# A change to a kernel

A Trainium2 kernel in raw Bass. Each change is traced through the code before it is run; then its result is given, and at the end why.

## The inputs

From the reference program:

~~~python
D_MODEL = 2048
BATCH = 1
SEQ = 256
DEPTH = 2
CHUNK = 64
EPS = 1e-6
M_HEADS = 8
M_DV = D_MODEL // 2 // M_HEADS
M_DK = M_DV // 2
M_CONV = 4
G_HEADS = 4
G_DV = D_MODEL // 2 // G_HEADS
G_DK = G_DV // 2
G_RANK = 16
G_TAU = 16.0
S5_GROUP = 16
S5_GROUPS = D_MODEL // S5_GROUP
S5_STATE = 64
D_FF = ((8 * D_MODEL) // 3 + 127) // 128 * 128
FFN_CONV = 3
M_QK = M_HEADS * M_DK
M_V = M_HEADS * M_DV
G_QK = G_HEADS * G_DK
G_V = G_HEADS * G_DV
SPLITS = (M_QK, M_QK, M_V, M_V, M_HEADS, M_HEADS, G_QK, G_QK, G_V, G_V, G_RANK)
SPLIT_IDX = tuple(np.cumsum(SPLITS)[:-1].tolist())
IN_WIDTH = sum(SPLITS)
MIX_WIDTH = M_V + G_V
N_EVEN = (DEPTH + 1) // 2
N_ODD = DEPTH // 2
kernel_name = "hybrid_mlstm_gla_s5_streaming_encoder"
~~~

The reference program's inputs, by name, type and shape:

~~~text
x: float32 [1, 256, 2048]
norm_mix: float32 [2, 2048]
norm_ffn: float32 [2, 2048]
ffn_w_up: float32 [2, 2048, 11008]
ffn_conv_w: float32 [2, 3, 11008]
ffn_conv_b: float32 [2, 11008]
ffn_w_down: float32 [2, 5504, 2048]
norm_final: float32 [2048]
w_in: float32 [1, 2048, 6176]
m_conv_w: float32 [1, 4, 1024]
m_conv_b: float32 [1, 1024]
m_b_igate: float32 [1, 8]
m_b_fgate: float32 [1, 8]
m_head_norm: float32 [1, 1024]
g_w_gate: float32 [1, 16, 512]
g_b_gate: float32 [1, 512]
g_head_norm: float32 [1, 1024]
w_out: float32 [1, 2048, 2048]
s5_lambda_re: float32 [1, 128, 64]
s5_lambda_im: float32 [1, 128, 64]
s5_log_dt: float32 [1, 128]
s5_b_re: float32 [1, 128, 64, 16]
s5_b_im: float32 [1, 128, 64, 16]
s5_c_re: float32 [1, 128, 16, 64]
s5_c_im: float32 [1, 128, 16, 64]
s5_d: float32 [1, 2048]
s5_w_glu: float32 [1, 2048, 2048]
s5_b_glu: float32 [1, 2048]
~~~

## The kernel

This version passes the check below. Parts that the changes do not touch are left out, as marked.

~~~python
import math
from contextlib import ExitStack, contextmanager
import concourse.bass as bass
from concourse import mybir
P = 128
D = 2048
L = 256
KT = D // P
FF = ((8 * D) // 3 + P - 1) // P * P
FT = FF // P
EPS = 1e-6
M_HEADS, M_DV, M_DK = 8, 128, 64
G_HEADS, G_DV, G_DK, G_RANK, G_TAU = 4, 256, 128, 16, 16.0
HEADS = M_HEADS + G_HEADS
M_W = M_DV + 1
HEAD_SLOTS = {3: ("g0",), 4: ("g1", "m0"), 5: ("g2", "m1"), 6: ("g3", "m2"), 7: ("m3",), 8: ("m4",), 9: ("m5",),
              10: ("m6",), 11: ("m7",)}
HEAD_ORDER = [x for k in HEAD_SLOTS for x in HEAD_SLOTS[k]]
TURN_ORDER = (0, 2, 3, 1)
LOW_ROWS = 32
GATED_ORDER = (0, 1, 2, 3, 8, 9, 10, 11, 12, 4, 5, 6, 7, 13, 14, 15)
MIX_ORDER = (0, 2, 1, 3)
AHEAD_FROM = 12
S5_P, S5_N = 16, 64
S5_G = D // S5_P
PAIRS = S5_G // 2
T5 = 4
# ... lines 28 to 34 stand in the diff
RING = 4
LEAD = 2
LEAD_DN = 3
DOWN_BLOCKS = [8, 7, 7, 7, 7, 7]
ROT_FREE = 19
XA = 8
IN_TILES = 49
B_IN, B_OUT = 0, 2 * IN_TILES
B_UP0 = B_OUT + 2 * KT
B_DN0 = B_UP0 + 4 * FT
B_GLU = B_DN0 + 6 * KT
B_UP1 = B_GLU + 2 * KT
B_DN1 = B_UP1 + 4 * FT
B_END = B_DN1 + 6 * KT
V_GROUPS, V_BLOCKS = 4, 8
Q_OUT = IN_TILES - KT
Q_UP0 = Q_OUT + KT
Q_DN0 = Q_UP0 + 2 * FT
Q_GLU = Q_DN0 + KT
Q_UP1 = Q_GLU + KT
Q_DN1 = Q_UP1 + 2 * FT
N_UP0 = Q_OUT - 1
N_GLU = N_UP0 + 2 * FT
# ... lines 58 to 60 left out
for _name, _n in (("g_mix0", KT), ("g_ffn0", KT), ("g_mix1", KT), ("g_ffn1", KT), ("g_final", KT),
                  ("up0", FT * 8), ("up1", FT * 8), ("mconv", 8 * 5), ("b_i", 1), ("b_f", 1),
# ... lines 63 to 68 left out
class Chain:
    def __init__(self, eng, sem):
        self.eng, self.sem, self.n, self.off = eng, sem, 0, 0
# ... lines 72 to 76 left out
    def loop(self, start, end, per):
        n0 = self.n
        with self.eng.Fori(start, end) as i:
# ... lines 80 to 83 left out
def hybrid_encoder(nc, t, out):
    f32, f32r, i32, u32 = mybir.dt.float32, mybir.dt.float32r, mybir.dt.int32, mybir.dt.uint32
    ACT, ALU = mybir.ActivationFunctionType, mybir.AluOpType
    V, A, G, TE = nc.vector, nc.scalar, nc.gpsimd, nc.tensor
    MUL, ADD, SUB, MAX, MIN = ALU.mult, ALU.add, ALU.subtract, ALU.max, ALU.min
    ctx = ExitStack()
    with ctx:
        def sem(name):
            return ctx.enter_context(nc.semaphore(name))
# ... lines 93 to 101 left out
        hi = sb("hi", [P, RING, BW], f32r)
        lo = sb("lo", [P, RING, BW], f32r)
# ... lines 104 to 119 left out
        ones = sb("ones", [P, P])
        pick = sb("pick", [P, 24], f32r)
        ssq = sb("ssq", [P, L])
        root_t, rstd_t = sb("root_t", [P, L // P]), sb("rstd_t", [P, L // P])
        sqt = sb("sqt", [P, L])
        rstd = sb("rstd", [P, L])
        sqt_root = sb("sqt_root", [P, L])
        ut = sb("ut", [P, 2, 4, L])
        th = sb("th", [P, 2, L])
# ... lines 129 to 153 left out
        with ExitStack() as phase:
            aa = ph("aa", [P, FT, 2, L], f32r)
# ... lines 156 to 175 left out
        psum = [ctx.enter_context(nc.psum_tensor(f"bank{i}", [P, 512], f32)) for i in range(8)]
        acc = psum[0:2]
        pb = psum[2:8]
        def col(name, j=0, n=P):
            return par[0:n, COLS[name] + j:COLS[name] + j + 1]
        ones_l = ones[:, 0:1].broadcast_to([P, L])
# ... lines 182 to 187 left out
        bd = th[:, :, :].rearrange("p a b -> p (a b)").rearrange("p (s m d c) -> p s m d c", s=2, m=4, d=2)
# ... lines 189 to 205 left out
        def num_bank(j):
            return pb[4 + j % 2]
# ... lines 208 to 211 left out
        def turn_bank(k):
            return pb[{0: 0, 2: 2, 3: 4, 1: 0}[k // 4] + k % 4 // 2]
# ... lines 214 to 218 left out
        by_sin = [acc[1 - o][:, :].rearrange("p (a m c) -> p a m c", a=2, m=4) for o in range(2)]
        rdat = lowt[:, :, :].rearrange("p s (m c) -> p s m c", m=4)
        states = pb[2:6]
        rr5, rr5_first = rstd[:, 0:C5], pb[1][:, 0:C5]
# ... lines 223 to 227 left out
                          ).then_inc(ys_in[x], 16)
        def window(s):
            return k_win[:, s, 0:T5 * S5_P * T5].rearrange("p (j c r) -> p j c r", j=T5, c=S5_P)
        def tiles(x, k0, k1):
            return x[:, k0:k1, :].rearrange("p k (j c) -> p j k c", j=T5)
        z5 = nt[:, 2:8, :].rearrange("p a b -> p (a b)").rearrange("p (n m) -> p n m", m=PAIRS)
        z = lambda n: z5[:, n, :]
        lam = nt[:, 8, 0:3 * PAIRS].rearrange("p (a m) -> p a m", a=3)
        zv_all = nt[:, 9:16, :].rearrange("p a b -> p (a b)").rearrange("p (n v m) -> p n v m", v=2, m=PAIRS)
        zv = lambda n: zv_all[:, n - 6, :, :]
        MAGIC = 1.5 * 2.0 ** 23
        logits_new = sem("logits_new")
        params_in, gate_in, s5_in = sem("params_in"), sem("gate_in"), sem("s5_in")
        x_in = [sem(f"x_in{q}") for q in range(4)]
# ... lines 242 to 248 stand in the diff
        act_chain, dve_chain, pool_chain = sem("act_chain"), sem("dve_chain"), sem("pool_chain")
        ssq_ready, norm_sum, norm_root = sem("ssq_ready"), sem("norm_sum"), sem("norm_root")
        last_square = sem("last_square")
        norm_diag, norm_wide = sem("norm_diag"), sem("norm_wide")
        xh_new, xl_new = sem("xh_new"), sem("xl_new")
        poly_new = sem("poly_new")
        gains_in, gl_new, qk_scaled, sum_scaled = sem("gains_in"), sem("gl_new"), sem("qk_scaled"), sem("sum_scaled")
        tanh_done = sem("tanh_done")
        qk_tap = sem("qk_tap")
        scaled_new, tap_new = sem("scaled_new"), sem("tap_new")
        a_new, ah_new, al_new = sem("a_new"), sem("ah_new"), sem("al_new")
        fin_gain = sem("fin_gain")
        fin_new, out_sem = sem("fin_new"), sem("out_sem")
        s5_kt_new, s5_kt_turned = sem("s5_kt_new"), sem("s5_kt_turned")
# ... lines 263 to 289 left out
        u_st_new, u_or_new, pe_turn = sem("u_st_new"), sem("u_or_new"), sem("pe_turn")
        ys_in = [sem(f"ys_in{x}") for x in range(len(Y_PARTS))]
        glh_new, gll_new = sem("glh_new"), sem("gll_new")
        def place(b0, n, j):
            return (b0 + j) % RING, (b0 + j) // RING + 1, n // RING
        def act_split(a, b0, n, i, js):
            for j in js:
                s, first, per = place(b0, n, j)
                a.wait_ge(raw_full[s], 16 * first + 16 * per * i)
                if b0 + j >= RING or not isinstance(i, int):
                    a.wait_ge(block_used, b0 + j - RING + 1 + n * i)
                A.activation(hi[:, s, :], raw[:, s, :], ACT.Copy).then_inc(hi_done, 1)
        def dve_split(v, b0, n, i, js):
            for j in js:
                s, _, _ = place(b0, n, j)
# ... lines 305 to 311 stand in the diff
            k, total = 0, sum(blocks)
            for m, nk in enumerate(blocks):
                s, _, _ = place(b0, n, j0 + m)
                p.wait_ge(lo_done, b0 + j0 + m + 1 + n * i)
                ready(k + nk)
                for x in range(nk):
# ... lines 318 to 324 stand in the diff
                        TE.matmul(bank[:, L:], lo[:, s, w], x2(k)[:, 0, :], start=False, stop=False)
# ... lines 326 to 331 stand in the diff
            A.activation(lowt[:, q % 2, :], acc[q % 2][:, L:], ACT.Copy, **kw).then_inc(low_done, 1)
        def joined(v, q, low):
            v.wait_ge(low_done, low)
            return V.tensor_tensor(sumt[:, q % 2, :], acc[q % 2][:, 0:L], lowt[:, q % 2, :], ADD)
        def pool_squares(g, chain, n, q0, new=tile_read):
            g.wait_ge(new, q0 + 1)
            chain(G.tensor_tensor(ssq[:, :], h[:, 0, :], h[:, 0, :], MUL))
            for i in range(1, KT - 1):
                g.wait_ge(new, q0 + 1 + i)
                chain(G.tensor_tensor(sqt[:, :], h[:, i, :], h[:, i, :], MUL))
                ins = G.tensor_tensor(ssq[:, :], ssq[:, :], sqt[:, :], ADD)
                if i < KT - 2:
                    chain(ins)
            ins.then_inc(ssq_ready, 1)
# ... lines 346 to 355 stand in the diff
            TE.matmul(pb[5][:, L:], ones[:, :], rstd[:, :], start=True, stop=True).then_inc(norm_wide, 1)
        def act_norm(a, n):
            a.wait_ge(norm_sum, n)
            A.activation(root_t[:, :], pb[5][:, 0:L // P], ACT.Sqrt, bias=col("eps"),
                         scale=1.0 / D).then_inc(norm_root, 1)
        def dve_last_square(v, done, value):
            v.wait_ge(done, value)
            V.tensor_tensor(sqt_root[:, :], h[:, KT - 1, :], h[:, KT - 1, :], MUL).then_inc(last_square, 1)
        def dve_norm(v, chain, n):
            dve_diag(v, chain, n)
            dve_spread(v, n)
        def dve_diag(v, chain, n):
            v.wait_ge(norm_root, n)
            chain(V.reciprocal(rstd_t[:, :], root_t[:, :]))
# ... lines 370 to 390 left out
        def _(sp):
# ... lines 392 to 396 left out
            def fetch(b0, n, i, j, src, width):
                s, _, _ = place(b0, n, j)
                if b0 + j >= RING or not isinstance(i, int):
                    sp.wait_ge(lo_done, b0 + j - RING + 1 + n * i)
                sp.dma_start(raw[:, s, 0:width], src).then_inc(raw_full[s], 16)
            def fetch_columns(name, b0, blocks, base=0):
                w = t[name]
                for j in range(4):
                    fetch(b0, 4, 0, j, w[base + j, :, :], BW)
                with sp.Fori(1, blocks // 4) as i:
                    for j in range(4):
                        fetch(b0, 4, i, j, w[base + 4 * i + j, :, :], BW)
                for j in range(blocks // 4 * 4, blocks):
                    fetch(b0, 4, 0, j, w[base + j, :, :], BW)
            def fetch_down(name, b0, before=None, start=0):
                w = t[name]
                def pair(i):
                    for m in range(2):
# ... lines 415 to 418 left out
                        for j, nk in enumerate(DOWN_BLOCKS):
                            fetch(b0, 12, i, 6 * m + j, w[2 * i + m, :, k * P:(k + nk) * P], nk * P)
                            k += nk
# ... lines 422 to 425 left out
                with sp.Fori(start, KT // 2) as i:
# ... lines 427 to 448 left out
            fetch_columns("up0", B_UP0, 4 * FT)
# ... lines 450 to 482 left out
            def freed(groups):
                sp.wait_ge(block_used, B_GLU - len(DOWN_BLOCKS) + groups)
# ... lines 485 to 528 left out
            with sp.Fori(2, KT // 2) as i:
                for j in range(4):
                    fetch(B_GLU, 4, i, j, w[4 * i + j, :, :], BW)
            fetch_columns("up1", B_UP1, 4 * FT)
            fetch_down("down1", B_DN1)
            for q, (k0, k1) in enumerate(OUT_PARTS):
                sp.wait_ge(fin_new, q + 1)
                sp.dma_start(out[:, k0:k1, :], fin[:, k0:k1, :]).then_inc(out_sem, 16)
            sp.wait_ge(out_sem, 16 * len(OUT_PARTS))
        @block.gpsimd
        def _(g):
# ... lines 540 to 543 left out
            G.memset(ones[:, :], 1.0).then_inc(consts_ready, 1)
# ... lines 545 to 710 left out
            for i in range(KT - 1):
                g.wait_ge(tile_read, Q_OUT + 1 + i)
                chain(G.tensor_tensor(sqt[:, :], h[:, i, :], h[:, i, :], MUL))
                if i == 0:
                    chain(G.tensor_scalar(ssq[:, :], sqt[:, :], 1.0, None, MUL))
                else:
                    ins = G.tensor_tensor(ssq[:, :], ssq[:, :], sqt[:, :], ADD)
# ... lines 718 to 729 left out
            g.wait_ge(block_used, B_DN0)
# ... lines 731 to 734 left out
            g.wait_ge(al_new, FT)
            chain(G.memset(bd[:, :, :, :, :], 0.0))
            chain(G.memset(ssq[:, :], 0.0))
# ... lines 738 to 765 left out
            def tile_squares(kt):
                g.wait_ge(tile_read, Q_DN0 + 1 + kt)
                x = h[:, kt, :]
                chain(G.tensor_tensor(sqt[:, :], x, x, MUL))
                ins = G.tensor_tensor(ssq[:, :], ssq[:, :], sqt[:, :], ADD)
# ... lines 771 to 810 left out
        def _(a):
# ... lines 812 to 818 left out
            A.activation(sqt_root[:, 0:1], ones[:, 0:1], ACT.Copy)
# ... lines 820 to 849 left out
            for x in range(G_HEADS):
                ins = A.activation(xk[:, 1, x, :], pb[x // 2][:, (x % 2) * L:(x % 2) * L + L], ACT.Identity,
# ... lines 852 to 885 left out
            with a.Fori(1, 4) as i:
                qk_tile(i, 0)
                qk_tile(i, 1)
            for i in range(8):
# ... lines 890 to 896 left out
                if i % 2 == 1:
                    g = i // 2
                    a.wait_ge(block_used, B_IN + 34 + V_BLOCKS * (g + 1))
                    bank = pb[5] if g % 2 == 0 else acc[1]
                    if g < 2:
                        ins = A.activation(m_vals[:, 1, 4 * g:4 * g + 4, 0:M_DV],
                                           bank[:, :].rearrange("p (m b) -> p m b", m=4), ACT.Copy,
                                           scale=rstd_t[:, 1:2])
                    else:
                        ins = A.activation(g_vals[:, 1, 4 * P * (g - 2):4 * P * (g - 1)], bank[:, :], ACT.Copy,
# ... lines 907 to 926 left out
            for k in range(16):
# ... lines 928 to 933 left out
                if k == 9:
                    a.wait_ge(dd_new, 1)
                    A.activation(head_roots[:, 0:4, :], head_sums[:, 0:4, :], ACT.Sqrt, scale=4.0 / M_DV)
                    A.activation(head_roots[:, 8:12, :], head_sums[:, 8:12, :], ACT.Sqrt, bias=col("eps4"),
# ... lines 938 to 942 left out
                if k == 12:
                    a.wait_ge(dd_new, 2)
                    A.activation(head_roots[:, 4:8, :], head_sums[:, 4:8, :], ACT.Sqrt,
                                 scale=4.0 / M_DV).then_inc(root_heads, 1)
                    A.activation(root_t[0:1, 0:1], ones[0:1, 0:1], ACT.Tanh)
# ... lines 948 to 954 left out
                A.activation(th[:, k % 2, :], sumt[:, (17 + k) % 2, :], ACT.Tanh,
# ... lines 956 to 958 left out
            gain_high(a, 0, 0, tile_read, Q_OUT + 1)
            def out_pair(i):
                act_split(a, B_OUT + LEAD, 4, i, range(2))
                gain_high(a, 0, 2 * i - 1, tile_read, Q_OUT + 2 * i)
                act_split(a, B_OUT + LEAD, 4, i, range(2, 4))
                gain_high(a, 0, 2 * i, tile_read, Q_OUT + 1 + 2 * i)
            with a.Fori(1, KT // 2) as i:
                out_pair(i)
            def ffn(b_up, b_dn, q_up, n, layer):
                act_split(a, b_up + LEAD, 4, 0, range(0, 1))
                gain_high(a, layer, KT - 1, *((tile_read, Q_OUT + KT) if layer == 0 else (glu_new, KT)))
                act_split(a, b_up + LEAD, 4, 0, range(1, 2))
                act_split(a, b_up + LEAD, 4, 0, range(2, 3))
                def first_tap(i, m, o):
                    a.wait_ge(scaled_new, 2 * layer * FT + 1 + m + 2 * i)
                    if not isinstance(i, int) or i > 0:
                        a.wait_ge(a_new, layer * FT + i)
# ... lines 976 to 979 left out
                def high(i, to, at):
                    a.wait_ge(a_new, layer * FT + i + 1)
                    A.activation(to[:, bass.ds(i - at, 1), 0, :], th[:, 1:2, :], ACT.Copy).then_inc(ah_new, 1)
                def up_pair(i, to, at, last=False):
# ... lines 984 to 989 left out
                    a.wait_ge(conv_new, 8 + 2 * layer * FT + 1 + 2 * i)
                    A.activation(th[:, 0, :], cg[:, :], ACT.Silu).then_inc(tanh_done, 1)
# ... lines 992 to 999 left out
                if layer == 0:
# ... lines 1001 to 1007 left out
                    with a.Fori(3, KT + 3) as i:
# ... lines 1009 to 1014 left out
                    with a.Fori(ROT_FREE, FT - 1) as i:
                        up_pair(i, aa, 0)
                else:
                    with a.Fori(1, XA) as i:
                        up_pair(i, aa, 0)
                    with a.Fori(XA, XA + KT) as i:
                        up_pair(i, xx, XA)
                    with a.Fori(XA + KT, FT - 1) as i:
                        up_pair(i, aa, 0)
                up_pair(FT - 1, aa, 0, last=True)
                if layer == 0:
                    down_and_store(0, 0)
                    down_and_store(0, 1)
                    with a.Fori(1, KT // 2 - 1) as i:
# ... lines 1029 to 1032 left out
                    A.activation(root_t[0:1, 0:1], ones[0:1, 0:1], ACT.Sqrt).then_inc(yg_pair, 1)
# ... lines 1034 to 1036 left out
                    A.activation(sqt_root[:, 0:C5], pb[5][:, 0:C5], ACT.Sqrt, bias=col("eps"),
                                 scale=1.0 / D).then_inc(norm_root, 1)
                    store_c(KT // 2 - 1, 1)
                    store_p_t(KT // 2 - 1, 1)
                else:
                    def final_gain(k):
                        a.wait_ge(tile_read, Q_DN1 + 1 + k)
                        A.activation(fin[:, bass.ds(k, 1), :], h[:, bass.ds(k, 1), :], ACT.Copy,
                                     scale=par[:, bass.ds(COLS["g_final"] + k, 1)]).then_inc(fin_gain, 1)
                    def down(i, m, end):
                        act_split(a, b_dn + LEAD_DN, 12, i, range(6 * m, 6 * m + 2))
                        if m == 1 or not (isinstance(i, int) and i == 0):
                            final_gain(2 * i + m - 1)
                        act_split(a, b_dn + LEAD_DN, 12, i, range(6 * m + 2, end))
                    down(0, 0, 6)
                    down(0, 1, 12)
                    with a.Fori(1, KT // 2 - 1) as i:
                        down(i, 0, 6)
# ... lines 1055 to 1060 stand in the diff
                a.wait_ge(s5_kt_new, kt + 1)
                a.dma_start(s5_c[kt, :, :], cp[:, s, :, :, :].rearrange("p a m n -> p (a m n)")
                            ).then_inc(s5_dma_c[s], 16)
            def gained(i, s):
                kt = 2 * i + s
                a.wait_ge(tile_read, Q_DN0 + 1 + kt)
                A.activation(us[:, :, bass.ds(kt, 1), :].squeeze(2),
                             h[:, bass.ds(kt, 1), :].squeeze(1).rearrange("p (c j) -> p j c", j=T5), ACT.Copy,
                             scale=par[:, bass.ds(COLS["g_mix1"] + kt, 1)]).then_inc(us_new, 1)
            def store_u(i):
                a.wait_ge(us_new, 2 * i + 2)
                if not (isinstance(i, int) and i == 0):
                    a.wait_ge(u_out, 16 * i)
                a.dma_start(u_dram[i, :, :].rearrange("p (j n) -> p j n", j=T5),
                            us[:, :, bass.ds(2 * i, 2), :].rearrange("p j k c -> p j (k c)")).then_inc(u_out, 16)
# ... lines 1076 to 1084 left out
            def store_p_t(i, s):
# ... lines 1086 to 1091 left out
                A.activation(pt_t.rearrange("p (w m n) -> p m w n", w=2, m=4),
                             pb[0][:, :].rearrange("p (m w n) -> p m w n", m=4, w=2), ACT.Copy)
                k = pb[2][:, 0:S5_P * T5].rearrange("p (c r) -> p c r", r=T5)
# ... lines 1095 to 1098 left out
                half = 4 * S5_N
                for part in range(2):
                    a.dma_start(s5_p[kt, :, half * part:half * (part + 1)].rearrange("(w x) n -> x w n", w=2),
# ... lines 1102 to 1109 left out
            def down_and_store(i, m):
                act_split(a, B_DN0 + LEAD_DN, 12, i, range(6 * m, 6 * m + 2))
# ... lines 1112 to 1116 left out
                act_split(a, B_DN0 + LEAD_DN, 12, i, range(6 * m + 2, 6 * m + 4))
# ... lines 1118 to 1122 left out
                act_split(a, B_DN0 + LEAD_DN, 12, i, range(6 * m + 4, 6 * m + (5 if glu_next else 6)))
# ... lines 1124 to 1131 left out
            def gelu(x):
                a.wait_ge(y_done, 2 * x + 2)
                A.activation(yg[:, x // 2, :, x % 2 * 2:x % 2 * 2 + 2, :],
                             pb[x % 2][:, :].rearrange("p (m k c) -> p m k c", m=4, k=2),
# ... lines 1136 to 1144 left out
            def gate(i, m, ahead=False):
# ... lines 1146 to 1148 left out
                a.wait_ge(tile_read, Q_GLU + 1 + m + 4 * i)
                A.activation(th[:, m % 2, :], sumt[:, (Q_GLU + m) % 2, :], ACT.Tanh, scale=0.5,
                             bias=hb_glu[:, bass.ds(4 * i + m, 1)]).then_inc(tanh_done, 1)
            def scaled_wait(kt):
                if kt < 4:
                    a.wait_ge(uk_new, 2)
                elif kt < 12:
# ... lines 1156 to 1209 left out
            with a.Fori(1, KT // 4 - 1) as i:
# ... lines 1211 to 1217 left out
        def _(v):
# ... lines 1219 to 1228 left out
            v.wait_ge(block_used, 2)
            V.tensor_scalar(rows[:, 0, :], acc[0][0:8, 0:L], 1.0, None, MUL)
            V.tensor_scalar(rows[:, 1, :], acc[0][32:40, 0:L], 1.0, None, MUL)
            V.tensor_scalar(glr, acc[0][64:80, 0:L], 1.0, None, MUL).then_inc(tile_read, 1)
# ... lines 1233 to 1244 left out
            def gqk_raw(n):
                v.wait_ge(low_done, 1 + n)
                V.scalar_tensor_tensor(gqk[:, n, :], acc[(1 + n) % 2][:, 0:L], col("gqk_scale", n),
                                       lowt[:, (1 + n) % 2, :], MUL, ADD).then_inc(tile_read, 1)
            def gqk_scaled(n0, n1):
                v.wait_ge(tile_read, 1 + n1)
# ... lines 1251 to 1260 left out
            V.tensor_tensor(ssq[:, :], x_sq[:, 0, 0, :], x_sq[:, 0, 1, :], ADD).then_inc(first_sum, 1)
# ... lines 1262 to 1268 left out
            chain(V.tensor_scalar(rw, pb[5][:, L:], 1.0, None, MUL))
# ... lines 1270 to 1305 left out
            def qk_whole(i, m):
                joined(v, 9 + m, 9 + m + 2 * i).then_inc(tile_read, 1)
                v.wait_ge(tile_read, 10 + m + 2 * i)
# ... lines 1309 to 1343 left out
            def value_half(g):
                v.wait_ge(block_used, B_IN + 34 + V_BLOCKS * (g + 1))
                bank = pb[4] if g % 2 == 0 else acc[0]
                if g < 2:
                    ins = V.tensor_scalar(m_vals[:, 0, 4 * g:4 * g + 4, 0:M_DV],
                                          bank[:, :].rearrange("p (m b) -> p m b", m=4), rstd_t[:, 0:1], None, MUL)
                else:
                    ins = V.tensor_scalar(g_vals[:, 0, 4 * P * (g - 2):4 * P * (g - 1)], bank[:, :], rstd_t[:, 0:1],
# ... lines 1352 to 1363 left out
            def gla_copy(m):
                v.wait_ge(gla_mm, m + 1)
                s = m % 2
                if m == 0:
                    V.tensor_scalar(at[:, :, 1, :], pb[0][:, :].rearrange("p (h t) -> p h t", h=4), 1.0,
# ... lines 1369 to 1374 left out
                for x in range(2):
                    ins = V.copy_predicated(at[:, 2 * x:2 * x + 2, 0::2, :],
                                            mask.unsqueeze(1).unsqueeze(1).broadcast_to([P, 2, 2, P]),
                                            pb[2 * s + x][:, :].rearrange("p (h a t) -> p h a t", h=2, a=2))
                ins.then_inc(gla_copied, 1)
            for i in range(8):
                dve_split(v, B_IN + 36, 4, i, range(0 if i > 0 else 2, 4))
                if i == 0:
                    v.wait_ge(a_turned, 1)
                    V.tensor_scalar(a_t[:, :, :], pb[3][:, 0:4 * M_HEADS].rearrange("p (a b) -> p a b", a=4),
# ... lines 1385 to 1390 left out
            def exponents(m):
                s = m % 2
                v.wait_ge(nm_bc, m + 1)
                V.tensor_scalar(xe[:, s, 0:2, :].rearrange("p a t -> p (a t)"), pb[s][:, 0:L],
                                a_t[:, 0, m:m + 1], 0.0, ADD, MIN)
                V.tensor_scalar(xe[:, s, 2, :], pb[s][:, P:L], a_t[:, 1, m:m + 1], 0.0, ADD,
                                MIN).then_inc(xe_new, 1)
            def weights(m):
# ... lines 1399 to 1403 left out
                V.scalar_tensor_tensor(st[:, s, :, :].rearrange("p a t -> p (a t)"), pb[2 + s][:, 0:384],
# ... lines 1405 to 1446 left out
            for k in range(16):
# ... lines 1448 to 1473 left out
                joined(v, 17 + k, 17 + k).then_inc(tile_read, 1)
                v.wait_ge(tile_read, 18 + k)
                x = sumt[:, (17 + k) % 2, :]
                V.tensor_tensor(x, x, rw, MUL).then_inc(sum_scaled, 1)
                if k == 13:
                    gated_rows(12, 13)
                    mix_low(0)
                if k >= 14:
                    gated_rows(k - 1, k)
                v.wait_ge(tanh_done, 8 + 1 + k)
                if k < M_HEADS:
                    V.tensor_scalar(gates[:, k, :], th[:, k % 2, :], 1.0, col("g_mhead", k), ADD, MUL).then_inc(gate_new, 1)
                else:
                    V.scalar_tensor_tensor(gates[:, k, :], th[:, k % 2, :], 1.0, sumt[:, (17 + k) % 2, :],
                                           ADD, MUL).then_inc(gate_new, 1)
            gated_rows(15, 16)
# ... lines 1490 to 1495 stand in the diff
                V.tensor_tensor(h[:, 2 * i + m, :], acc[(q0 + m) % 2][:, L:], h[:, 2 * i + m, :],
                                ADD).then_inc(tile_read, 1)
            residual_tile(0, 0, Q_OUT, B_OUT + 2)
            dve_split(v, B_OUT + LEAD, 4, 0, range(2, 4))
            gain_low(v, 0, 0)
            residual_tile(0, 1, Q_OUT, B_OUT + 4)
            with chain.loop(1, KT // 2, 2) as i:
                for m in range(2):
                    dve_split(v, B_OUT + LEAD, 4, i, range(2 * m, 2 * m + 2))
                    gain_low(v, 0, 2 * i + m - 1)
                    residual_tile(i, m, Q_OUT, B_OUT + 2 * m + 2 + 4 * i)
            def ffn(b_up, b_dn, q_up, q_dn, n, layer):
                dve_last_square(v, *((tile_read, Q_OUT + KT) if layer == 0 else (glu_new, KT)))
                dve_split(v, b_up + LEAD, 4, 0, range(0, 1))
# ... lines 1510 to 1513 left out
                def whole(i, m):
                    joined(v, q_up + m, n_up + 1 + m + 2 * i).then_inc(tile_read, 1)
                def scale(i, m):
                    v.wait_ge(tile_read, q_up + 1 + m + 2 * i)
                    x = sumt[:, (q_up + m) % 2, :]
                    V.tensor_tensor(x, x, pb[5][:, L:], MUL).then_inc(scaled_new, 1)
                def taps(i, m, o):
                    v.wait_ge(tap_new, 2 * layer * FT + 1 + m + 2 * i)
# ... lines 1522 to 1528 left out
                def product(i):
                    v.wait_ge(conv_new, 8 + 2 * layer * FT + 2 + 2 * i)
                    v.wait_ge(tanh_done, 24 + layer * (FT + KT) + 1 + i)
                    V.tensor_tensor(th[:, 1, :], th[:, 0, :], cv[:, :], MUL).then_inc(a_new, 1)
                def low(i, to, at):
                    v.wait_ge(ah_new, layer * FT + 1 + i)
                    V.tensor_tensor(to[:, bass.ds(i - at, 1), 1, :], th[:, 1:2, :],
                                    to[:, bass.ds(i - at, 1), 0, :].bitcast(f32), SUB).then_inc(al_new, 1)
# ... lines 1537 to 1558 left out
                if layer == 0:
                    with chain.loop(1, FT - 1, 2) as i:
                        up_pair(i, aa, 0)
                else:
                    with chain.loop(1, XA, 2) as i:
                        up_pair(i, aa, 0)
                    with chain.loop(XA, XA + KT, 2) as i:
                        up_pair(i, xx, XA)
                    with chain.loop(XA + KT, FT - 1, 2) as i:
                        up_pair(i, aa, 0)
                up_pair(FT - 1, aa, 0, last=True)
                if layer == 0:
                    down_and_form(0, 0)
                    down_and_form(0, 1)
                    with chain.loop(1, KT // 2 - 1, 2) as i:
                        down_and_form(i, 0)
                        down_and_form(i, 1)
# ... lines 1576 to 1588 stand in the diff
                for d, (x, y) in enumerate(((cr, 2 * part), (ci, 1 - part))):
                    last = V.tensor_tensor(
                        pq_cp[:, d], x.unsqueeze(3).broadcast_to([P, 4, S5_P, T5]),
                        powers[:, bass.ds(4 * kt, 4), 0:T5, y].unsqueeze(2).broadcast_to([P, 4, S5_P, T5]), MUL)
                last.then_inc(s5_cq_new, 1)
            def output_sum(i, s, part):
                o = cp[:, s, part, :, :].rearrange("p m (c r) -> p m c r", c=S5_P)
                return V.tensor_tensor(o, pq_cp[:, 0], pq_cp[:, 1], SUB)
            def down_and_form(i, s):
                kt = 2 * i + s
                first = isinstance(i, int) and i == 0
                dve_split(v, B_DN0 + LEAD_DN, 12, i, range(6 * s, 6 * s + 1))
                v.wait_ge(bc_full[s], 32 * i + 32)
                if not first:
# ... lines 1603 to 1605 left out
                dve_split(v, B_DN0 + LEAD_DN, 12, i, range(6 * s + 1, 6 * s + 2))
                v.wait_ge(s5_cq_new, 3 * kt + 1)
                output_sum(i, s, 0).then_inc(s5_cq_new, 1)
                dve_split(v, B_DN0 + LEAD_DN, 12, i, range(6 * s + 2, 6 * s + 3))
                v.wait_ge(s5_cq_new, 3 * kt + 2)
                output_products(i, s, 1)
                dve_split(v, B_DN0 + LEAD_DN, 12, i, range(6 * s + 3, 6 * s + 4))
# ... lines 1613 to 1615 left out
                dve_split(v, B_DN0 + LEAD_DN, 12, i, range(6 * s + 4, 6 * s + (5 if glu_next else 6)))
                residual_tile(i, s, Q_DN0, B_DN0 + 6 * s + 6 + 12 * i)
            ffn(B_UP0, B_DN0, Q_UP0, Q_DN0, 2, 0)
            v.wait_ge(tile_read, Q_DN0 + KT)
            V.tensor_tensor(rstd[:, :], h[:, KT - 1, :], h[:, KT - 1, :], MUL).then_inc(sq_new, 1)
            v.wait_ge(block_used, B_GLU)
# ... lines 1622 to 1624 left out
            chain(V.reciprocal(rr5_first, sqt_root[:, 0:C5]))
# ... lines 1626 to 1671 left out
            def gated(i, m, ahead=False):
                joined(v, Q_GLU + m, N_GLU + 1 + m + 4 * i).then_inc(tile_read, 1)
                if ahead:
                    dve_split(v, B_GLU + LEAD, 8, i, range(2 * m + 2, 2 * m + 3))
                v.wait_ge(tanh_done, 24 + FT + 1 + m + 4 * i)
                chain(V.scalar_tensor_tensor(cg[:, :].rearrange("p (j c) -> p j c", j=T5),
                                             th[:, m % 2, :].rearrange("p (j c) -> p j c", j=T5), 1.0,
# ... lines 1679 to 1683 left out
            V.reciprocal(rr5, sqt_root[:, 0:C5]).then_inc(rr5_new, 1)
# ... lines 1685 to 1719 left out
            dve_last_square(v, tile_read, Q_DN1 + KT)
            dve_norm(v, chain, 5)
            for k0, k1 in OUT_PARTS:
                v.wait_ge(fin_gain, k1)
                x = fin[:, k0:k1, :]
                V.tensor_tensor(x, x, pb[5][:, L:].unsqueeze(1).broadcast_to([P, k1 - k0, L]), MUL).then_inc(fin_new, 1)
        @block.tensor
        def _(p):
# ... lines 1728 to 1733 left out
            for j in range(2):
                p.wait_ge(lo_done, j + 1)
                for x in range(BT):
                    k, w = BT * j + x, slice(x * P, x * P + P)
                    p.wait_ge(xl_new, k + 1)
                    TE.matmul(acc[0][:, 0:L], hi[:, j, w], xx[:, k, 0, :], start=k == 0, stop=False)
                    TE.matmul(acc[0][:, 0:L], hi[:, j, w], xx[:, k, 1, :], start=False, stop=False)
                    last = TE.matmul(acc[0][:, 0:L], lo[:, j, w], xx[:, k, 0, :], start=False, stop=k == KT - 1)
                last.then_inc(block_used, 1)
            def pairs_of_tiles(b0, q0, n, x2, ready, start=0):
                with p.Fori(start, n) as i:
                    for m in range(2):
                        pe_tile(p, b0, 4, i, 2 * m, q0 + m, 2 * i, two, x2, ready)
            def gate_logits():
                p.wait_ge(gate_in, 16)
                p.wait_ge(gl_new, 1)
                for x in range(G_HEADS):
                    last = TE.matmul(pb[x // 2][:, (x % 2) * L:(x % 2) * L + L], wg[:, x * P:(x + 1) * P], glr,
                                     start=True, stop=True)
                last.then_inc(z_done, 1)
            def first_norm(k):
                if k == 10:
                    p.wait_ge(first_sum, 1)
                    for x in range(L // P):
                        last = TE.matmul(pb[5][:, x:x + 1], ssq[:, x * P:(x + 1) * P], ones[:, 0:1],
# ... lines 1759 to 1763 left out
            for q, step in ((1, None), (2, None), (3, first_norm), (4, first_wide), (5, None)):
                pe_tile(p, B_IN + 2 * q, 4, 0, 0, q, 0, two, xx_at, always, step)
            gate_logits()
            pe_tile(p, B_IN + 12, 4, 0, 0, 6, 0, two, xx_at, always)
            pairs_of_tiles(B_IN + 14, 7, 5, xx_at, always)
            def value_blocks(g, js):
                banks = pb[4:6] if g % 2 == 0 else acc
                if js[0] == 0:
                    if g == 1:
                        p.wait_ge(tile_read, 17)
# ... lines 1774 to 1776 left out
                for j in js:
# ... lines 1778 to 1780 left out
                    for x in range(2):
                        k, w = 2 * j + x, slice(x * 4 * P, (x + 1) * 4 * P)
                        for half in range(2):
                            r = slice(half * P, (half + 1) * P)
                            TE.matmul(banks[half][:, :], xh[:, k, r], hi[:, s, w], start=k == 0, stop=False)
                            TE.matmul(banks[half][:, :], xh[:, k, r], lo[:, s, w], start=False, stop=False)
                            last = TE.matmul(banks[half][:, :], xl[:, k, r], hi[:, s, w], start=False,
                                             stop=k == KT - 1)
                    last.then_inc(block_used, 1)
            p.wait_ge(rows_new, 1)
            for half in range(2):
                for x in range(2):
                    last = TE.transpose(pb[3][:, (2 * x + half) * M_HEADS:(2 * x + half + 1) * M_HEADS],
                                        rows[:, 3 + x, half * P:(half + 1) * P], ident[0:M_HEADS, 0:M_HEADS])
            last.then_inc(a_turned, 1)
            def gla_level(m):
# ... lines 1797 to 1803 left out
                for x in range(G_HEADS):
                    if m == 0:
                        last = TE.matmul(pb[0][:, x * P:(x + 1) * P], xk[:, 0, x, 0:P], xk[:, 0, x, P:L],
                                         start=True, stop=True)
                        continue
                    for c in range(2):
                        w = slice(c * P, (c + 1) * P)
                        lhs, rhs = (xk[:, s, x, w], xk[:, s, x, w]) if m < 8 else (gqk[:, 4 + x, w], gqk[:, x, w])
                        last = TE.matmul(pb[2 * s + x // 2][:, (x % 2 * 2 + c) * P:(x % 2 * 2 + c + 1) * P],
# ... lines 1813 to 1819 left out
            def scores(m):
# ... lines 1821 to 1827 left out
                TE.matmul(pb[s][:, 0:L], pick[0:LOW_ROWS + M_HEADS, m:m + 1].broadcast_to([LOW_ROWS + M_HEADS, P]),
                          neg_m, start=True, stop=True).then_inc(nm_bc, 1)
                TE.matmul(pb[2 + s][:, 0:L], mqk[r, 4 + m // 2, 0:P], mqk[r, m // 2, :], start=True, stop=True)
                TE.matmul(pb[2 + s][:, L:L + P], mqk[r, 4 + m // 2, P:L], mqk[r, m // 2, P:L],
                          start=True, stop=True).then_inc(s_done, 1)
            def numerators(x):
                j, m = HEAD_ORDER.index(x), int(x[1])
                bank, s = num_bank(j), m % 2
                if j >= 2:
                    p.wait_ge(num_read, j - 1)
                if x[0] == "m":
                    p.wait_ge(st_new, m + 1)
                    w = [st[:, s, n, :] for n in range(3)]
                    u = [m_vals[:, half, m, :] for half in range(2)]
                else:
                    p.wait_ge(gla_copied, 9)
                    w = [at[:, m, n, :] for n in range(3)]
                    u = [g_vals[:, half, 2 * P * m:2 * P * (m + 1)] for half in range(2)]
                n = M_W if x[0] == "m" else 2 * P
                TE.matmul(bank[:, 0:n], w[0], u[0], start=True, stop=True)
                TE.matmul(bank[:, n:2 * n], w[1], u[0], start=True, stop=False)
                TE.matmul(bank[:, n:2 * n], w[2], u[1], start=False, stop=True).then_inc(num_done, 1)
            def heads_to_rows(q):
# ... lines 1851 to 1853 left out
                elif q == 2:
                    p.wait_ge(st_new, M_HEADS)
                elif q == 3:
# ... lines 1857 to 1864 left out
            for k in range(16):
                pe_tile(p, B_IN + 66 + 2 * k, 4, 0, 0, 17 + k, 0, two, xx_at, always)
# ... lines 1867 to 1876 left out
            def out_part(m, j):
                q, s = Q_OUT + m, place(B_OUT, 4, 2 * m + j)[0]
                bank = acc[q % 2]
                if j == 0:
                    p.wait_ge(tile_read, q - 1)
                p.wait_ge(lo_done, B_OUT + 2 * m + j + 1)
                for x in range(BT):
# ... lines 1884 to 1886 left out
                    if k == 0:
                        TE.matmul(bank[:, :], hi[:, s, w], aa[:, k, :, :], start=True, stop=False)
                        last = TE.matmul(bank[:, L:], lo[:, s, w], aa[:, k, 0, :], start=False, stop=False)
                    else:
                        TE.matmul(bank[:, L:], lo[:, s, w], aa[:, k, 0, :], start=False, stop=False)
                        last = TE.matmul(bank[:, :], hi[:, s, w], aa[:, k, :, :], start=False, stop=k == KT - 1)
                return last
            out_part(0, 0).then_inc(block_used, 1)
            out_part(1, 0)
            out_part(0, 1).then_inc(block_used, 1)
            out_part(1, 1).then_inc(block_used, 2)
            pairs_of_tiles(B_OUT, Q_OUT, KT // 2, aa_at, always, start=1)
            def ffn(b_up, b_dn, q_up, q_dn, n, layer):
                def first_pair(b_up, q_up, n):
                    x2 = up_at[layer]
                    def part(m, k0, k1):
                        bank = acc[(q_up + m) % 2]
                        if k0 == 0:
                            p.wait_ge(tile_read, q_up + m - 1)
                        for k in range(k0, k1):
# ... lines 1907 to 1914 left out
                            if k == 0:
                                TE.matmul(bank[:, :], hi[:, s, w], x2(k), start=True, stop=False)
                                last = TE.matmul(bank[:, L:], lo[:, s, w], x2(k)[:, 0, :], start=False, stop=False)
                            else:
                                TE.matmul(bank[:, L:], lo[:, s, w], x2(k)[:, 0, :], start=False, stop=False)
                                last = TE.matmul(bank[:, :], hi[:, s, w], x2(k), start=False, stop=k == KT - 1)
                        return last
                    part(0, 0, 8).then_inc(block_used, 1)
                    part(0, 8, 14)
                    part(1, 0, 5)
                    part(0, 14, KT).then_inc(block_used, 1)
                    part(1, 5, 8).then_inc(block_used, 1)
                    part(1, 8, KT).then_inc(block_used, 1)
                def first_rows(k):
                    if k in (0, 4, 8, 12, 14, 15):
                        p.wait_ge(xl_new, KT + layer * KT + {0: 4, 4: 8, 8: 12, 12: 14, 14: 15, 15: 16}[k])
                def second_rows(k):
                    if k == (5 if layer == 1 else 1):
                        pe_norm(p, n)
                    if k == 13:
                        pe_norm_wide(p, n)
                if layer == 1:
                    first_pair(b_up, q_up, n)
                else:
# ... lines 1939 to 1951 stand in the diff
                    kt_turn(0, s, s == 1)
                with p.Fori(1, KT // 2) as i:
                    for s in range(2):
                        down(i, s)
                        kt_turn(i, s, True)
            halves = [slice(S5_N * two, S5_N * (two + 1)) for two in range(2)]
            def kt_turn(i, s, wait):
                kt = 2 * i + s
                p.wait_ge(s5_kt_new, kt + 1)
                p.wait_ge(s5_pt_new, kt + 1)
                p.wait_ge(s5_bd_new, kt + 1)
                if wait:
                    p.wait_ge(s5_p_out, kt)
                for m in range(4):
                    for part in range(2):
                        TE.matmul(pb[2][32 * m:32 * m + 32, 0:T5 * S5_P], bd[:, s, m, part, :],
                                  cp[:, s, part, m, :], start=part == 0, stop=part == 1, skip_group_check=True)
                for m in range(4):
                    last = TE.transpose(pb[0][:, m * P:(m + 1) * P], pt[:, s, m, :, :].rearrange("p a n -> p (a n)"),
# ... lines 1971 to 1974 left out
            for j in range(T5):
                TE.matmul(pb[5][:, 0:C5], steps[:, j, :, :, :].rearrange("p w q r -> p (w q r)"),
                          ssq[:, :].rearrange("p (c j) -> p j c", j=T5)[:, j], start=j == 0, stop=False)
            p.wait_ge(sq_new, 5)
            for j in range(T5):
                last = TE.matmul(pb[5][:, 0:C5], steps[:, j, :, :, :].rearrange("p w q r -> p (w q r)"),
# ... lines 1981 to 1998 left out
            def chunk_outputs(i, j):
                kt, o, bank = 4 * i + j, j % 2, pb[j // 2]
# ... lines 2001 to 2007 left out
                for m in range(4):
                    for r in halves:
                        u = uu[r, i, m, j, :] if isinstance(i, int) else u_out_r[r, j, m, :]
                        TE.matmul(bank[r, cols[m]], t_op[r, j, m, :], u,
                                  start=o == 0 and m == 0, stop=False, skip_group_check=True)
# ... lines 2013 to 2019 left out
                for m in range(4):
                    for x, part in ((0, 0), (1, 1), (2, 1)):
                        for r in halves:
                            last = TE.matmul(bank[r, cols[m]], c_op[r, j, 4 * part + m, :], xo[o][r, x, m, :],
                                             start=False, stop=x == 2, skip_group_check=True)
# ... lines 2025 to 2031 left out
            with p.Fori(1, KT // 4) as i:
# ... lines 2033 to 2035 left out
            def glu_part(m, k0, k1):
                bank = acc[(Q_GLU + m) % 2]
                for k in range(k0, k1):
# ... lines 2039 to 2045 left out
                    if k == 0:
                        TE.matmul(bank[:, :], hi[:, s, w], xx[:, k, :, :], start=True, stop=False)
                        last = TE.matmul(bank[:, L:], lo[:, s, w], xx[:, k, 0, :], start=False, stop=False)
                    else:
                        TE.matmul(bank[:, L:], lo[:, s, w], xx[:, k, 0, :], start=False, stop=False)
                        last = TE.matmul(bank[:, :], hi[:, s, w], xx[:, k, :, :], start=False, stop=k == KT - 1)
# ... lines 2052 to 2056 left out
            glu_part(0, 0, 8).then_inc(block_used, 1)
# ... lines 2058 to 2060 left out
            glu_part(0, 14, KT).then_inc(block_used, 1)
            glu_part(1, 8, KT).then_inc(block_used, 2)
# ... lines 2063 to 2074 left out
def lay_out(inp):
# ... lines 2076 to 2091 left out
    for n in range(2):
        up = f["ffn_w_up"][n].reshape(D, 2, FT, P).transpose(0, 2, 1, 3).reshape(D, 2 * FT * P)
        arrays[f"up{n}"] = _blocks(up, 2 * FT)
        down = f["ffn_w_down"][n].reshape(FT, P, KT, P).transpose(2, 1, 0, 3)
        arrays[f"down{n}"] = np.ascontiguousarray(down).reshape(KT, P, FT * P)
# ... lines 2097 to 2105 left out
    for n in range(2):
        taps = np.concatenate([f["ffn_conv_w"][n], f["ffn_conv_b"][n][None]])
        put(f"up{n}", taps.reshape(4, 2, FT, P).transpose(3, 2, 1, 0))
# ... lines 2109 to 2141 left out
~~~

## The check

Each version is built for the chip and then run in the instruction-level simulator with its race detector on. The run must end, and the outputs must be finite and agree with the reference within bounds. A version can fail by a data race, a semaphore race, a deadlock, NaN or inf, wrong values, a read of memory that it has not written, or a refusal by the build. The simulator fills memory that was never written with NaN and refuses most reads of bytes that still belong to an earlier tile. The race detector takes semaphore waits and drains, with what follows from them, as order. Queue order serves between TensorE's matmuls and transposes, except in the row-tile case below; on another engine it does not order a compute instruction's write after an earlier compute instruction's read, whatever the distance. It also counts as data races, when nothing orders them, two engines on one PSUM bank and 32-partition quadrant, reads included; two matmuls from different row tiles of one tiling mode into one bank and quadrant; and two Pool instructions in which different Q7 cores both read or both write the same 16 partitions, the cores being counted from each operand's start partition. A wait on an engine's compute instruction covers its earlier compute instructions. Most reads of SBUF or PSUM bytes last written under another tensor's name are refused, padding included.

## Change 1, to the kernel above

~~~diff
--- before.py
+++ after.py
@@ -28,7 +28,7 @@
 C5 = L // T5
 MID = C5 // 2
 OP_SLOTS, ROT_SLOTS = 4, 8
-OUT_PARTS = [(0, 4), (4, 8), (8, 12), (12, 14), (14, 16)]
+OUT_PARTS = [(0, 1), (1, 4), (4, 8), (8, 12), (12, 16)]
 Y_PARTS = [(0, 4), (4, 8), (8, 12), (12, 14), (14, 16)]
 BT = 8
 BW = BT * P
@@ -242,7 +242,7 @@
         sq_new, first_sum = sem("sq_new"), sem("first_sum")
         raw_full = [sem(f"raw_full{i}") for i in range(RING)]
         hi_done, lo_done, block_used = sem("hi_done"), sem("lo_done"), sem("block_used")
-        tile_read = sem("tile_read")
+        tile_read, half_done = sem("tile_read"), sem("half_done")
         low_done, conv_new = sem("low_done"), sem("conv_new")
         gate_new, glu_new = sem("gate_new"), sem("glu_new")
         consts_ready, masks_ready = sem("consts_ready"), sem("masks_ready")
@@ -305,7 +305,7 @@
                 v.wait_ge(hi_done, b0 + j + 1 + n * i)
                 V.tensor_tensor(lo[:, s, :], raw[:, s, :], hi[:, s, :].bitcast(f32),
                                 SUB).then_inc(lo_done, 1)
-        def pe_tile(p, b0, n, i, j0, q, q_i, blocks, x2, ready, step=None):
+        def pe_tile(p, b0, n, i, j0, q, q_i, blocks, x2, ready, step=None, late=0):
             bank = acc[q % 2]
             if q >= 2 or not isinstance(q_i, int):
                 p.wait_ge(tile_read, q - 1 + q_i)
@@ -318,7 +318,9 @@
                     w = slice(x * P, x * P + P)
                     if step is not None:
                         step(k)
-                    if k == 0:
+                    if k >= total - late:
+                        last = TE.matmul(bank[:, :], hi[:, s, w], x2(k)[:, :, :], start=False, stop=k == total - 1)
+                    elif k == 0:
                         TE.matmul(bank[:, :], hi[:, s, w], x2(k)[:, :, :], start=True, stop=False)
                         last = TE.matmul(bank[:, L:], lo[:, s, w], x2(k)[:, 0, :], start=False, stop=False)
                     else:
@@ -326,6 +328,11 @@
                         last = TE.matmul(bank[:, :], hi[:, s, w], x2(k)[:, :, :], start=False,
                                          stop=k == total - 1)
                     k += 1
+                if late and k == total:
+                    last.then_inc(half_done, 1)
+                    for x in range(nk - late, nk):
+                        last = TE.matmul(pb[1][:, 0:L], lo[:, s, x * P:x * P + P], x2(k - nk + x)[:, 0, :],
+                                         start=x == nk - late, stop=x == nk - 1)
                 last.then_inc(block_used, 1)
         def low_half(a, q, used, **kw):
             a.wait_ge(block_used, used)
@@ -346,10 +353,13 @@
             g.wait_ge(ssq_ready, n - 1)
         def pe_norm(p, n):
             p.wait_ge(ssq_ready, n - 1)
+            for x in range(L // P):
+                TE.matmul(pb[5][:, x:x + 1], ssq[:, x * P:(x + 1) * P], ones[:, 0:1], start=x == 0, stop=False,
+                          skip_group_check=True)
             p.wait_ge(last_square, n - 1 if n < 3 else n - 2)
             for x in range(L // P):
-                TE.matmul(pb[5][:, x:x + 1], ssq[:, x * P:(x + 1) * P], ones[:, 0:1], start=True, stop=False)
-                last = TE.matmul(pb[5][:, x:x + 1], sqt_root[:, x * P:(x + 1) * P], ones[:, 0:1], start=False, stop=True)
+                last = TE.matmul(pb[5][:, x:x + 1], sqt_root[:, x * P:(x + 1) * P], ones[:, 0:1], start=False, stop=True,
+                                 skip_group_check=True)
             last.then_inc(norm_sum, 1)
         def pe_norm_wide(p, n):
             p.wait_ge(norm_diag, n if n < 3 else n - 1)
@@ -1055,6 +1065,7 @@
                         down(i, 1, 12)
                     down(KT // 2 - 1, 0, 6)
                     down(KT // 2 - 1, 1, 12 - LEAD_DN)
+                    A.activation(root_t[0:1, 0:1], ones[0:1, 0:1], ACT.Sqrt)
                     final_gain(KT - 1)
             def store_c(i, s):
                 kt = 2 * i + s
@@ -1490,6 +1501,12 @@
             mix_low(2)
             mix_low(3)
             dve_split(v, B_OUT + LEAD, 4, 0, range(1, 2))
+            def last_residual(q, used, half):
+                v.wait_ge(half_done, half)
+                chain(V.tensor_tensor(h[:, KT - 1, :], acc[q % 2][:, 0:L], h[:, KT - 1, :], ADD))
+                chain(V.tensor_tensor(h[:, KT - 1, :], acc[q % 2][:, L:], h[:, KT - 1, :], ADD))
+                v.wait_ge(block_used, used)
+                V.tensor_tensor(h[:, KT - 1, :], pb[1][:, 0:L], h[:, KT - 1, :], ADD).then_inc(tile_read, 1)
             def residual_tile(i, m, q0, used):
                 v.wait_ge(block_used, used)
                 chain(V.tensor_tensor(h[:, 2 * i + m, :], acc[(q0 + m) % 2][:, 0:L], h[:, 2 * i + m, :], ADD))
@@ -1576,13 +1593,16 @@
                     down_and_form(KT // 2 - 1, 0)
                     down_and_form(KT // 2 - 1, 1)
                 else:
-                    def down(i, js):
+                    def down(i, js, half=0):
                         for m in range(2):
                             dve_split(v, b_dn + LEAD_DN, 12, i, js[m])
-                            residual_tile(i, m, q_dn, b_dn + 6 * m + 6 + 12 * i)
+                            if half and m:
+                                last_residual(q_dn + KT - 1, b_dn + 6 * KT, half)
+                            else:
+                                residual_tile(i, m, q_dn, b_dn + 6 * m + 6 + 12 * i)
                     with chain.loop(0, KT // 2 - 1, 2) as i:
                         down(i, (range(6), range(6, 12)))
-                    down(KT // 2 - 1, (range(6), range(6, 12 - LEAD_DN)))
+                    down(KT // 2 - 1, (range(6), range(6, 12 - LEAD_DN)), half=1)
             def output_products(i, s, part):
                 kt = 2 * i + s
                 cr, ci = bc_in[:, s, 1, :, 0, :], bc_in[:, s, 1, :, 1, :]
@@ -1939,13 +1959,15 @@
                     pe_tile(p, b_up, 4, 0, 0, q_up, 0, two, up_at[layer], always, first_rows)
                     pe_tile(p, b_up, 4, 0, 2, q_up + 1, 0, two, up_at[layer], always, second_rows)
                 pairs_of_tiles(b_up, q_up, FT, up_at[layer], always, start=1)
-                def down(i, m):
+                def down(i, m, late=0):
                     pe_tile(p, b_dn, 12, i, 6 * m, q_dn + m, 2 * i, DOWN_BLOCKS, down_at[layer],
-                            lambda k: p.wait_ge(al_new, layer * FT + k))
+                            lambda k: p.wait_ge(al_new, layer * FT + k), late=late)
                 if layer == 1:
-                    with p.Fori(0, KT // 2) as i:
+                    with p.Fori(0, KT // 2 - 1) as i:
                         down(i, 0)
                         down(i, 1)
+                    down(KT // 2 - 1, 0)
+                    down(KT // 2 - 1, 1, late=7)
                     return
                 for s in range(2):
                     down(0, s)
~~~

### Trace

1. The hunks in order:
 - `OUT_PARTS` becomes (0,1),(1,4),(4,8),(8,12),(12,16); it touches `fin`, `fin_gain`, `fin_new`, `out_sem`.
 - New semaphore `half_done`.
 - `pe_tile` gains `late`: the last `late` k values skip their `lo` matmul in the acc bank. After the last hi matmul comes a `half_done` increment, then the skipped products into `pb[1][:, 0:L]`.
 - `pe_norm` issues the `ssq` matmuls into `pb[5]` columns 0 and 1 before the `last_square` wait, with one start only.
 - ACT gets a one-element Sqrt into `root_t[0:1, 0:1]` before `final_gain(KT - 1)`.
 - New `last_residual` on DVE: acc bank, `pb[1]`, `h[:, 15]`, two chained adds.
 - DVE `down` calls it for the last tile.
 - TensorE `down` loops over 7 pairs, then issues pair 7 statically with `late=7` on its second tile.

2. `OUT_PARTS`. DVE runs `v.wait_ge(fin_gain, k1)` with k1 = 1, 4, 8, 12, 16. `final_gain(k)` increments once for each k in rising order, so fin_gain = 1 covers tile 0 and 16 covers tile 15. There are still five parts, so SP waits for fin_new 1 to 5 and out_sem 80 = 16·5. The parts cover 0..16 without overlap. A part of width 1 gives a [P,1,L] operand and a matching broadcast. `Y_PARTS` is a separate list and keeps its five semaphores. Closed.

3. `pe_tile`, shapes. FT = (5461 + 127)//128 = 43, and DOWN_BLOCKS sums to 8+35 = 43. With late = 7 the special branch begins at k = 36, exactly the first k of the last block (nk = 7). Thus k = 36..42 run hi × (high, low) into the whole acc bank, with stop at 42. k = 0 is not late, so the start=True branch still runs.
 After the block, k = 43 = total. The added loop has x = 0..6, with `lo[:, s, x*P...]` and `x2(43 - 7 + x)` = x2(36..42). Start is at x = 0 and stop at x = 6. `s` is still the last block's slot. All 43 lo products are present once: 36 in acc's upper half, 7 in `pb[1]`.
 Could another tile take this branch? `late` defaults to 0 and `if late and` is false there.

4. Is the slot still held while the pb[1] matmuls read `lo`? `block_used` is incremented on the last of them, after the reads. One increment per block remains, total B_END. These are the last blocks of the kernel, so no refill follows either.

5. Static pair 7 on TensorE. i = 7: for m = 1, q = Q_DN1+1 and q_i = 14, so tile_read is awaited at Q_DN1+14, i.e. tile 13 (same bank) read. lo_done is awaited up to b_dn+6+5+1+84 = b_dn+96. The slot comes from b0+j0+m, and the stride 12 is a multiple of RING = 4, so it holds for any i. The loop now covers i = 0..6. Counts match.

6. Who else uses `pb[1]`? In the printed code it serves the gate logits, exponents, GLA, the head transposes (`turn_bank`), `rr5_first`, S5 outputs and gelu, all before the second FFN. Before the last block TensorE waits `al_new` ≥ 43+43 = 86. That is DVE's last `low`, which waits for ACT's last `high`, and a wait on a compute instruction covers its engine's earlier compute instructions. Any read of `pb[1]` by ACT or DVE up to there is ordered before the write. After it ACT does splits from `raw`, `final_gain` from `h`, the one-element Sqrt and norm 5's root from `pb[5]`; DVE does splits and residuals on acc, and reads `pb[1]` only in `last_residual`'s third add. No bank conflict on the printed lines.

7. `last_residual`. q = Q_DN1+15 has the parity of Q_DN1+1, the bank TensorE used. `half_done` reaches 1 with the k = 42 matmul, and matmuls complete in program order by the Trainium skill's TensorE page, so the whole acc bank is final. DVE reads acc while TensorE writes `pb[1]`: two different banks, so no PSUM collision. The third add waits block_used = b_dn+96, equal to the old 6+6+84 = 96. Each add reads one PSUM tensor and one SBUF tensor, which the PSUM page allows. The first two adds are chained, so the third sees finished data. `tile_read` is incremented once, giving Q_DN1+16.
 Does the extra chained add upset `chain.loop(..., 2)`? It is outside the loop, whose body still holds two chained adds per trip.
 Can DVE block before the splits TensorE needs? `dve_split` of js 6..8 reaches offset 3+84+8 = 95, the last block, and precedes the waits. No cycle.

8. `pe_norm`, written bits. The x = 0 matmul with start=True clears the bits of `pb[5]`'s bank in all four quadrants and writes column 0. The x = 1 matmul with start=False finds column 1's bit clear and overwrites. The two `sqt_root` matmuls find set bits and add. This is the PSUM page's first idiom: first_mm only once, disjoint columns. `skip_group_check=True` is on all four. `pb[5][:, L:]` keeps its data, since only bits are cleared, and `pe_norm_wide` starts its own group.

9. `pe_norm`, moved write. Which order did `last_square` give to `pb[5]`?
 - n = 2: at k = 1 of the second up tile TensorE has already waited tile_read ≥ q_up = Q_OUT+16. `last_square` needs that same tile_read before its square, so no DVE read of `pb[5]` lies between.
 - n = 4: the exact call in `first_pair` is left out, but part(1, 0, 5) waits tile_read ≥ Q_UP1, all GLU tiles joined, and `ssq_ready` 3 must have arrived. The printed gate lines after that work from `th` and `sumt`; a few gate lines are left out.
 - n = 5: `ssq_ready` 4 follows Pool's squares of tiles up to 14, whose tile_read covers every DVE `scale` reading `pb[5][:, L:]`. ACT's last `pb[5]` read, `act_norm` for 4, is before those.
 `ssq` itself is finished at `ssq_ready`, and `norm_sum` still comes after both reads. Closed as far as the printed lines reach.

10. The ACT Sqrt. It reads `ones`, written at the start, and writes `root_t[0,0]`. DVE's reciprocal of `root_t` for norm 4 precedes the scaled up tiles, and ACT has since waited `a_new` and `tile_read` from DVE. That write after read is ordered.
 `act_norm` for norm 5 then writes all of `root_t`, on the same engine, with `final_gain(15)` and its wait between. Is this a write-write race? `norm_sum` descends from DVE and Pool, which wait on nothing of ACT after the Sqrt, so no semaphore orders the pair. The check denies queue order on ACT for a write after an earlier read; this pair is two writes. The memory page states ScalarE's queue is strict FIFO. The dummy value is never read. A small risk remains. Final gain's Copy is in every table set, so its result is unaffected.

11. `dve_last_square` waits tile_read Q_DN1+16, after the third add; ACT's `final_gain(15)` waits likewise. Pool reads only h tiles 0..14 before, so the three in-place adds on tile 15 meet no other reader.

12. Forecast. The sums are complete, counts agree and the banks are disjoint. The riskiest new access is DVE reading acc under TensorE's `pb[1]` matmuls, closed by `v.wait_ge(half_done, half)` and the different bank. The unsynchronised double write of `root_t[0,0]` on ACT is the leading residual doubt, then the earlier `pb[5]` write at norm 4. Passing is expected.

Verdict before the run: it passes the check (chance of passing: 84 in 100).

### Result

The version failed with a data race.

~~~text
RaceCondition: Single-core race (core 0)
WRITE(root_t) without proper synchronization with prior op WRITE(root_t) which is Activation instruction #1758, but this WRITE is only synchronized with Activation instructions through #1757.
Prior Instruction I-4490 : ACT Activation out=[dt.float32@root_t_set:[[2, 1], [1, 1]]] in=[dt.float32@ones_set:[[128, 1], [1, 1]], 0, 1, 0] func=ActivationFunctionType.Sqrt 
Current Instruction I-4494 : ACT Activation wait:S[norm_sum]>=5 out=[dt.float32@root_t_set:[[2, 128], [1, 2]]] in=[dt.float32@bank7_set:[[512, 128], [1, 2]], dt.float32@par_set+872:[[873, 128], [1, 1]], 0.00048828125, 0] func=ActivationFunctionType.Sqrt  update:S[norm_root]++1
~~~

## Trying a fix

Step 10 already found this pair. The prior write is I-4490, Activation #1758, the new one-element Sqrt into `root_t`. The current write is I-4494, `act_norm` behind norm_sum>=5, ordered only through #1757. The repair can supply ACT's wait on its own completion: fin_gain at 16.

~~~diff
--- before.py
+++ after.py
@@ -1068,4 +1068,5 @@
                     A.activation(root_t[0:1, 0:1], ones[0:1, 0:1], ACT.Sqrt)
                     final_gain(KT - 1)
+                    a.wait_ge(fin_gain, KT)
             def store_c(i, s):
                 kt = 2 * i + s
~~~

`final_gain` increments fin_gain once for each of 16 tiles, so the wait for KT counts every increment. The last comes from the Copy after the Sqrt, and a wait on a compute instruction covers that engine's earlier compute instructions, so `act_norm` writes `root_t` in order. That Copy needs only the last tile_read, which does not depend on norm 5, so no cycle forms. No count changes. A race in the final parts could still be hidden, but the message came late, which makes that unlikely. Chance of passing: 93 in 100.

The patched version passed the check.

The run confirms that ACT's wait on its own fin_gain orders the two `root_t` writes, and it shows no further fault; the patched version was not run on a chip. The patch cures the fault and keeps every hunk. It also makes the norm's root wait until `final_gain(KT - 1)` has finished, which the pair does not need. So the repair did not have to use fin_gain: a semaphore incremented by the one-element Sqrt, and awaited on ACT before `act_norm`, would order the pair without waiting for that Copy.

## Why change 1 failed

The check takes waits and drains as order and, between compute instructions, lets queue order serve only between TensorE's matmuls and transposes, except in the row-tile case, so two ACT writes to one element need a wait or a drain that covers the first. Before the change, the previous `root_t` write was, as far as the printed lines show, norm 4's root, long before the ACT splits from which norm 5's sum descends. Some ACT lines of the second FFN are left out.

The PSUM page calls ScalarE's queue strict FIFO. A late dummy write would spoil one root; with a Copy between, harm looks unlikely.

The trace in hindsight. Step 10 went wrong in its closing. It named the exact pair and wrote "no semaphore orders the pair", then dismissed it because "this pair is two writes", because the queue is strict FIFO, and because the dummy value is never read.

The sentence about a write after an earlier read gives no licence for two ACT writes. Strict FIFO was taken as completion order, without a page that says so. An unread value does not help either, since the race is between the writes.

The printed code decides it: the new line has no `then_inc`, and `act_norm` waits, before writing `root_t[:, :]`, on `norm_sum` alone, which descends from no ACT increment at or after the Sqrt. The call for norm 5 is in left-out lines, but the message shows that instruction with its one wait. Step 12 should have ranked this first instead of calling it "residual doubt". The recounts in steps 3, 5 and 7 hold. Step 9's doubt about `pb[5]` concerns lines that the patched version keeps and that passed with it.

To carry over. When an instruction is added whose result nobody reads, such as a dummy activation that preloads a table, its write still counts. Find the next write of its destination and check that a drain stands between the two, if both are on one engine, or that a wait before the second descends from a drain, or from the increment of a compute instruction, at or after the dummy on that engine. Under this checker ACT's queue order does not order two writes.
